# A change to a kernel

A Trainium2 kernel in Tile for eight cores. Each change is traced through the code before it is run; then its result is given, and at the end why.

## The inputs

From the reference program:

~~~python
D_MODEL = 1024
BATCH = 1
SEQ = 512
DEPTH = 1
N_MEM = 256
XATTN_HEADS = 4
XATTN_HEAD_DIM = D_MODEL // XATTN_HEADS
D_FF = 2816
GLA_HEADS = 4
GLA_DK = 64
GLA_DV = 128
GLA_KEY_W = GLA_HEADS * GLA_DK
GLA_VAL_W = GLA_HEADS * GLA_DV
GATE_RANK = 16
GATE_TAU = 16.0
CHUNK = 64
CONV_W = 512
CONV_K = 3
D_MIX = GLA_VAL_W + CONV_W
EPS = 1e-6
IN_SPLITS = (GLA_KEY_W, GLA_KEY_W, GLA_VAL_W, GLA_VAL_W, GATE_RANK, GATE_RANK,
             CONV_W, CONV_W, CONV_W)
D_IN = sum(IN_SPLITS)
kernel_name = "hybrid_gla_shortconv_macaron_memxattn"
_drawn_inputs = setup_float32
def setup_float32(seed: int = 0) -> dict:
    key = jax.random.key(0)
    ks = iter(jax.random.split(key, 40))
    def dense(shape, fan_in):
        return jax.random.normal(next(ks), shape, jnp.float32) * (fan_in ** -0.5)
    def gain(shape):
        return 1.0 + 0.02 * jax.random.normal(next(ks), shape, jnp.float32)
    def small(shape, scale=0.02, offset=0.0):
        return offset + scale * jax.random.normal(next(ks), shape, jnp.float32)
    L = DEPTH
    return {
        "x": jax.random.normal(next(ks), (BATCH, SEQ, D_MODEL), jnp.float32),
        "mem": jax.random.normal(next(ks), (BATCH, N_MEM, D_MODEL), jnp.float32),
        "ffn1_norm": gain((L, D_MODEL)),
        "ffn1_w_gate": dense((L, D_MODEL, D_FF), D_MODEL),
        "ffn1_w_up": dense((L, D_MODEL, D_FF), D_MODEL),
        "ffn1_w_down": dense((L, D_FF, D_MODEL), D_FF),
        "mix_norm": gain((L, D_MODEL)),
        "w_in": dense((L, D_MODEL, D_IN), D_MODEL),
        "gate_fwd_w": dense((L, GATE_RANK, GLA_KEY_W), GATE_RANK),
        "gate_fwd_b": small((L, GLA_KEY_W), 0.5, 1.0),
        "gate_bwd_w": dense((L, GATE_RANK, GLA_KEY_W), GATE_RANK),
        "gate_bwd_b": small((L, GLA_KEY_W), 0.5, 1.0),
        "gla_norm": gain((L, GLA_VAL_W)),
        "conv_w": dense((L, CONV_K, CONV_W), CONV_K),
        "conv_b": small((L, CONV_W)),
        "w_out": dense((L, D_MIX, D_MODEL), D_MIX),
        "xattn_norm": gain((L, D_MODEL)),
        "mem_norm": gain((L, D_MODEL)),
        "xattn_w_q": dense((L, D_MODEL, D_MODEL), D_MODEL),
        "xattn_w_kv": dense((L, D_MODEL, 2 * D_MODEL), D_MODEL),
        "xattn_w_o": dense((L, D_MODEL, D_MODEL), D_MODEL),
        "ffn2_norm": gain((L, D_MODEL)),
        "ffn2_w_gate": dense((L, D_MODEL, D_FF), D_MODEL),
        "ffn2_w_up": dense((L, D_MODEL, D_FF), D_MODEL),
        "ffn2_w_down": dense((L, D_FF, D_MODEL), D_FF),
        "final_norm": gain((D_MODEL,)),
    }
def setup_float32(seed=0):
    import zlib
    import numpy as np
    out = dict(_drawn_inputs(seed))
    spreads = {}
    factors = {'ffn1_norm': 4.826,
     'gate_bwd_w': 2.696,
     'gla_norm': 8.0,
     'conv_b': 5.562,
     'xattn_norm': 8.0,
     'mem_norm': 8.0,
     'ffn2_norm': 8.0,
     'final_norm': 2.805}
    for name, (base, spread) in spreads.items():
        noise = np.random.default_rng([zlib.crc32(name.encode()), seed]).standard_normal(out[name].shape)
        drawn = base * np.exp(spread * noise) if base else spread * noise
        out[name] = __import__('jax').numpy.asarray(drawn.astype(out[name].dtype))
    for name, factor in factors.items():
        out[name] = (out[name] * factor).astype(out[name].dtype)
    return out
def setup_inputs():
    return {k: jnp.asarray(v).astype(jnp.bfloat16) for k, v in setup_float32(0).items()}
~~~

## The kernel

This version passes the check below. Parts that the changes do not touch are left out, as marked.

~~~python
import concourse.bass as bass
import concourse.masks as masks
from concourse import mybir
BF = mybir.dt.bfloat16
F32 = mybir.dt.float32
HF = mybir.dt.float16
AF = mybir.ActivationFunctionType
OP = mybir.AluOpType
GROUP = [list(range(8))]
EPS = 1e-6
XS = 1.0 / 16
NB, BT = 2, 256
FT = [(0, 128), (128, 128), (256, 96)]
def input_shard_spec():
    a = ("core_a", "core_b", "hbm")
    h = ("core_a", "core_b")
    return {
        "ffn1_w_gate": (None, None, a), "ffn1_w_up": (None, None, a), "ffn1_w_down": (None, None, a),
        "ffn2_w_gate": (None, None, a), "ffn2_w_up": (None, None, a), "ffn2_w_down": (None, None, a),
        "mix_norm": (None, a), "xattn_norm": (None, a), "ffn2_norm": (None, a), "final_norm": (a,),
        "gate_fwd_w": (None, None, h), "gate_bwd_w": (None, None, h),
        "gate_fwd_b": (None, h), "gate_bwd_b": (None, h),
        "gla_norm": (None, a), "conv_w": (None, None, a), "conv_b": (None, a),
        "w_out": (None, None, a), "xattn_w_q": (None, None, h), "xattn_w_o": (None, h, None),
    }
def kernel(tc, ins, outs):
    nc = tc.nc
    ET = mybir.EngineType
    with (
        tc.sbuf_pool(name="w", bufs=1) as wp,
        tc.sbuf_pool(name="t", bufs=2) as tp,
        tc.psum_pool(name="pa", bufs=6) as pa,
        tc.psum_pool(name="pb", bufs=2) as pb,
    ):
        with tc.manual_schedule(engines={ET.PE, ET.DVE, ET.Activation, ET.Pool, ET.SP}):
            _body(tc, nc, ins, outs, wp, tp, pa, pb)
def _body(tc, nc, ins, outs, wp, tp, pa, pb):
    V, S, P, G, Q = nc.vector, nc.scalar, nc.tensor, nc.gpsimd, nc.sync
    mm = P.matmul
    def W(shape, dt, name, tag=None, bufs=None):
        return wp.tile(shape, dt, name=name, tag=tag or name, bufs=bufs)
    def PA(name="pa"):
        return pa.tile([128, 512], F32, name=name, tag="pa")
    def PB(name="pb"):
        return pb.tile([128, 512], F32, name=name, tag="pb")
    def PBh(name="pbh"):
        return pb.tile([128, 1024], HF, name=name, tag="pb")
    def PAb(name="pab"):
        return pa.tile([128, 1024], BF, name=name, tag="pa")
    def PBb(name="pbb"):
        return pb.tile([128, 1024], BF, name=name, tag="pb")
# ... lines 52 to 58 left out
    S.dma_start(out=rows8[:], in_=ins["ffn1_norm"][0].rearrange("(k p) -> k p", p=128))
    S.preload_act_table_set("natural_log_exp_and_others")
    xn = [W([128, 2, 2, 512], BF, f"xn{b}") for b in range(NB)]
    xsrc = ins["x"][0].rearrange("(t p) d -> p t d", p=128)
    wgu = [[W([128, 8, 352], BF, f"w{c}0", f"w{c}") for c in "gu"]]
    wdn = [W([128, 24, 128], BF, "wdn0", "wdn")]
    def ld_gu(i, k):
        for c in range(2):
            ld_g(i, c, k)
    def ld_g(i, c, k):
        src = ins[f"ffn{i + 1}_w_{'up' if c else 'gate'}"][0].rearrange("(k p) n -> p k n", p=128)
        Q.dma_start(out=wgu[i][c][:, k:k + 4, :], in_=src[:, k:k + 4, :])
    def ld_dn(i):
        src = ins[f"ffn{i + 1}_w_down"][0].rearrange("(r q) n -> q r n", q=352)
        s01 = src[0:256].rearrange("(p f) r n -> p r f n", f=2)
        Q.dma_start(out=wdn[i][:, 0:16, :].rearrange("p (r f) n -> p r f n", f=2), in_=s01)
        Q.dma_start(out=wdn[i][0:96, 16:24, :], in_=src[256:352, :, :])
    for h in range(2):
        Q.dma_start(out=xn[0][:, h, :, :], in_=xsrc[:, 0:2, h * 512:(h + 1) * 512])
# ... lines 78 to 92 left out
    def ld(dst, off, n):
        Q.dma_start(out=wi[:, :, dst:dst + n], in_=win[:, :, bass.ds(off, n)])
# ... lines 95 to 105 left out
    def pool_vectors():
        for i, nm in ((16, "mix_norm"), (17, "xattn_norm"), (18, "ffn2_norm")):
            G.dma_start(out=rows[i:i + 1, :], in_=ins[nm][:, :])
        G.dma_start(out=rows[19:20, :], in_=ins["final_norm"].rearrange("(a b) -> a b", a=1))
        G.dma_start(out=rows[21:22, 0:64], in_=ins["gla_norm"][:, :])
        G.dma_start(out=rows[21:22, 64:128], in_=ins["conv_b"][:, :])
    def mix_loads():
        V.memset(wi[0:1, 0, 128:129], 0.0)
        ld(128, hd * 64, 64)
        ld(192, 2592 + pid * 64, 64)
        ld(0, 1024 + pid * 64, 64)
        ld(64, 2080 + pid * 64, 64)
# ... lines 118 to 121 left out
    def late_loads():
        V.memset(wkv[0:1, 0, 0:1], 0.0)
        kvs = ins["xattn_w_kv"][0].rearrange("(k p) n -> p k n", p=128)
        Q.dma_start(out=wkv[:, :, 0:256], in_=kvs[:, :, bass.ds(hd * 256, 256)])
        Q.dma_start(out=wkv[:, :, 256:512], in_=kvs[:, :, bass.ds(1024 + hd * 256, 256)])
    def later_loads():
        for i in range(2):
            Q.dma_start(out=wout[64 * i:64 * i + 64, :, :],
                        in_=ins["w_out"][0, 512 * i:512 * i + 512, :].rearrange("(r p) n -> p r n", p=64))
        Q.dma_start(out=wq[:], in_=ins["xattn_w_q"][0].rearrange("(k p) n -> p k n", p=128))
        Q.dma_start(out=wo[:], in_=ins["xattn_w_o"][0].rearrange("(c p) n -> p c n", p=128))
    pidp = P.partition_id()
    jp = pidp % 2
    jv = V.partition_id() % 2
    ones = W([128, 128], BF, "ones")
    V.memset(ones[:], 1.0)
    mhalf = W([128, 2], F32, "mhalf")
    V.memset(mhalf[:], -0.5)
    quarter = W([8, 1], BF, "quarter")
    V.memset(quarter[:], XS * XS / 1024)
    onesh = W([128, 128], HF, "onesh")
    V.memset(onesh[:], 1.0)
    eps = W([128, 1], F32, "eps")
    V.memset(eps[:], EPS)
    epsx = W([128, 1], F32, "epsx")
    V.memset(epsx[:], EPS * XS * XS)
    c40 = W([128, 1], F32, "c40")
    V.memset(c40[:], 40.0)
    leig = W([128, 1], F32, "leig")
    V.memset(leig[:], -2.0794415416798357)
    ident = W([128, 128], HF, "ident")
    V.tensor_copy(ident[:], identb[:])
    carry = W([128, BT], F32, "carry")
    G.memset(carry[:], 1.0)
    G.memset(carry[:].rearrange("p (c t) -> p c t", t=64)[:, :, 0:1], 0.0)
    msk = W([128, 2, 128], BF, "msk")
    G.memset(msk[:], 1.0)
    G.affine_select(out=msk[:, 0, :], in_=msk[:, 0, :], compare_op=OP.is_ge, fill=0.0, base=0,
                    pattern=[[1, 128]], channel_multiplier=-1)
    G.affine_select(out=msk[:, 1, :], in_=msk[:, 1, :], compare_op=OP.is_ge, fill=0.0, base=0,
                    pattern=[[-1, 128]], channel_multiplier=1)
    G.memset(msk[0:64, 0, 64:128], 0.0)
    G.memset(msk[64:128, 1, 0:64], 0.0)
    g8 = W([128, 8], F32, "g8")
    gc = W([128, 32], F32, "gc")
    g8m = W([128, 8], F32, "g8m")
    gx = W([128, 4], F32, "gx")
    gx0 = W([128, 1], F32, "gx0")
    g3h = W([128, 1], F32, "g3h")
    xg3 = [W([128, BT], F32, f"xg3{b}") for b in range(NB)]
    def columns_first():
        ps = PBb()
        P.transpose(ps[:, 0:8], rows8[:], identb[0:8, 0:8])
        V.tensor_scalar(out=g8[:], in0=ps[:, 0:8], scalar1=XS, scalar2=None, op0=OP.mult)
    def columns_rest():
        ps = PBb()
        P.transpose(ps[:, 0:32], rows[:, :], identb[0:32, 0:32])
        V.tensor_copy(gc[:], ps[:, 0:32])
        V.tensor_scalar(out=gx[:], in0=gc[:, 16:20], scalar1=XS, scalar2=None, op0=OP.mult)
        V.tensor_scalar(out=gx0[:], in0=gc[:, 16:17], scalar1=0.5, scalar2=None, op0=OP.mult)
        V.tensor_scalar(out=g3h[:], in0=gc[:, 19:20], scalar1=0.5, scalar2=None, op0=OP.mult)
        V.tensor_scalar(out=g8m[:], in0=gc[:, 8:16], scalar1=XS, scalar2=None, op0=OP.mult)
    actg = [[W([m, 8, BT], HF, f"actg{f}{b}") for f, (o, m) in enumerate(FT)] for b in range(NB)]
    mixg = [W([128, 8, BT], HF, f"mixg{b}") for b in range(NB)]
    every = [[W([128, 8, BT], HF, f"ev{s}{b}") for b in range(NB)] for s in range(2)]
    ev8 = [[W([8, BT], BF, f"evq{s}{b}") for b in range(NB)] for s in range(2)]
    every += every
    ev8 += ev8
    evl = [[every[1][b][:].rearrange("p r f -> p (r f)")[:, t * 1024:(t + 1) * 1024].rearrange("p (r f) -> p r f", r=8)
            for t in range(2)] for b in range(NB)]
    evql = [[W([8, 128], BF, f"evql{b}{t}") for t in range(2)] for b in range(NB)]
    vwog = W([128, 8, 128], HF, "vwog")
    flat = lambda ll: [t[:] for l in ll for t in l]
    xT = [W([128, 8, BT], HF, f"xT{b}") for b in range(NB)]
    memT = W([128, 8, 256], HF, "memT")
    xres = [[W([128, BT], F32, f"xres{s}{b}", f"xres{b}", 2) for b in range(NB)] for s in range(4)]
    bc = {}
    col = {}
    def turn(src, h, ps):
        for k in range(4):
            for i in range(2):
                P.transpose(ps[:, (2 * k + i) * 128:(2 * k + i + 1) * 128], src[:, h, i, k * 128:(k + 1) * 128], identb[:])
        return ps
    def turned(ps, dst, g, h, act=False):
        if act:
            for k in range(4):
                S.activation(out=dst[:, 4 * h + k, :], in_=ps[:, k * BT:(k + 1) * BT], func=AF.Copy, scale=g[:, 4 * h + k:4 * h + k + 1])
            return
        V.tensor_tensor(out=dst[:, 4 * h:4 * h + 4, :], in0=ps[:].rearrange("p (k t) -> p k t", k=4),
                        in1=g[:, 4 * h:4 * h + 4].unsqueeze(2).to_broadcast([128, 4, BT]), op=OP.mult)
    def row_sums(src, t, ss):
        junk = tp.tile([128, 2, 512], BF, name="junk", tag="junk", bufs=1)
        S.activation(out=junk[:], in_=src[:, :, t, :], func=AF.Square, accum_out=ss[:, t % 2:t % 2 + 1])
    def rstd16(key, ss):
        l = tp.tile([128, 2], F32, name="ssl")
        S.activation(out=l[:], in_=ss[:], func=AF.Ln, scale=XS * XS / 1024, bias=epsx[:])
        c = W([128, 2], F32, f"col{key}")
        S.activation(out=c[:], in_=l[:], func=AF.Exp, scale=-0.5)
        col[key] = c
        return c
    dgs = {}
    def diag(key):
        dg = dgs[key] = tp.tile([128, 2, 128], HF, name="dg")
        for t in range(2):
            V.tensor_scalar(out=dg[:, t, :], in0=ident[:], scalar1=col[key][:, t:t + 1], scalar2=None, op0=OP.mult)
    def col_to_rows(key, name=None):
        ps = PB("bcx")
        mm(ps[:, 0:BT], onesh[:], dgs[key][:].rearrange("p a b -> p (a b)"), start=True, stop=True)
        bc[key] = W([128, BT], F32, f"bc{key}") if name is None else W([128, BT], F32, name[0], name[1], bufs=name[2])
        S.copy(bc[key][:], ps[:, 0:BT])
    def residual_T():
        ps = PBb("res")
        off = (pidp // 4) * 1024 + (pidp % 4) * 128
        for b in range(NB):
            for t in range(2):
                P.transpose(ps[:, (2 * b + t) * 128:(2 * b + t + 1) * 128], xn[b][:].rearrange("p h t d -> p (h t d)")[:, bass.ds(off + t * 512, 128)], identb[:])
        return ps
    with tc.collective(
        replica_groups=GROUP, sems=26,
        shared_outs=flat(actg) + [t[:] for t in mixg] + flat(every[0:2]) + flat(ev8[0:2]) + flat(evql) + [vwog[:]],
    ) as cc:
        nsem = [0]
        def send(dst, src, repeat, group=None):
            if group is None:
                group = [1]
            if len(group) == 1:
                group += [cc.sems[nsem[0]], 0]
                nsem[0] += 1
            group[2] += cc.remote_dma_broadcast_einops(dst, src, remote_sem=group[1], repeat=repeat)
            group.append(dst)
            if len(group) == 3 + group[0]:
                cc.wait_inc(group[1], group[2], acquire=group[3:])
        def gu_mm(i, rhs, f, c, ps, ks):
            o, m = FT[f]
            for k in ks:
                mm(ps[:m, 0:BT], wgu[i][c][:, k, f:256:2] if f < 2 else wgu[i][c][:, k, 256:352], rhs[:, k, :], start=k == 0, stop=k == 7)
        def gu_sil(f, pg, r):
            o, m = FT[f]
            gs = tp.tile([128, BT], F32, name="gs")
            V.tensor_tensor(out=gs[:m], in0=pg[:m, 0:BT], in1=r[:m, :], op=OP.mult)
            sil = tp.tile([128, BT], HF, name="sil")
            S.activation(out=sil[:m], in_=gs[:m], func=AF.Silu)
            return sil
        def gu_fin(b, f, sil, pu, group):
            o, m = FT[f]
            act = tp.tile([128, BT], HF, name="act", bufs=4)
            V.scalar_tensor_tensor(out=act[:m], in0=pu[:m, 0:BT], scalar=XS, in1=sil[:m], op0=OP.mult, op1=OP.mult)
            send(actg[b][f][:], act[:m], "R p f -> S p R f", group)
        def gu_act(b, f, pg, pu, r, group):
            gu_fin(b, f, gu_sil(f, pg, r), pu, group)
        def gu(i, b, rhs, r, groups, fs=range(3)):
            for f in fs:
                pg, pu = PA("pg"), PA("pu")
                gu_mm(i, rhs, f, 0, pg, range(8))
                gu_mm(i, rhs, f, 1, pu, range(8))
                gu_act(b, f, pg, pu, r, groups[f])
        def down_mm(i, b, ps, fs=range(3), c0=0, c1=BT, Rs=range(8)):
            for f in fs:
                o, m = FT[f]
                for R in Rs:
                    mm(ps[:, c0:c1], wdn[i][:m, 2 * R + f if f < 2 else 16 + R, :], actg[b][f][:, R, c0:c1],
                       start=f == 0 and R == 0, stop=f == 2 and R == 7)
            return ps
        xg = {}
        def gained(s, b):
            t = xg[(s, b)] = tp.tile([128, BT], F32, name="xg", bufs=2)
            V.tensor_scalar(out=t[:], in0=xres[s][b][:], scalar1=gx[:, s:s + 1], scalar2=None, op0=OP.mult)
        def update(s, b, ps, scale, r, mid=None, late=False):
            y = ps[:, 0:BT]
            if r is not None:
                t = tp.tile([128, BT], F32, name="ybc")
                V.tensor_tensor(out=t[:], in0=y, in1=r[:], op=OP.mult)
                y = t[:]
            pay = tp.tile([128, BT], HF, name="pay")
            V.scalar_tensor_tensor(out=pay[:], in0=y, scalar=gx[:, s:s + 1] if scale == 1.0 else gx0[:], in1=xg[(s, b)][:], op0=OP.mult, op1=OP.add)
            pair = [2] if s == 0 or s == 2 and b == 0 else None
            send(every[s][b][:], pay[:], "R p f -> S p R f", pair)
            xnew = xres[s + 1][b]
            V.scalar_tensor_tensor(out=xnew[:], in0=y, scalar=scale, in1=xres[s][b][:], op0=OP.mult, op1=OP.add)
            sq = tp.tile([128, BT], BF, name="sq")
            if late:
                mid()
            S.activation(out=sq[:], in_=xnew[:], func=AF.Square)
            if mid is not None and not late:
                mid()
            pq = PB("ssq")
            mm(pq[0:1, 0:BT], ones[:, 0:1], sq[:], start=True, stop=True)
            sqr = tp.tile([1, BT], BF, name="sqr")
            V.tensor_copy(sqr[:], pq[0:1, 0:BT])
            send(ev8[s][b][:], sqr[:], "R p f -> S (R p) f", pair)
        def last(b, t, ps, r, mids, end):
            sl = slice(t * 128, t * 128 + 128)
            y = tp.tile([128, 128], F32, name="ybc", tag="ybcl")
            V.tensor_tensor(out=y[:], in0=ps[:, sl], in1=r[:, sl], op=OP.mult)
            xgo = tp.tile([128, 128], HF, name="xgo")
            xnew = tp.tile([128, 128], F32, name="xlast")
            def pre():
                V.scalar_tensor_tensor(out=xgo[:], in0=y[:], scalar=g3h[:], in1=xg3[b][:, sl], op0=OP.mult, op1=OP.add)
            if not end:
                pre()
            V.scalar_tensor_tensor(out=xnew[:], in0=y[:], scalar=0.5 / XS, in1=xres[3][b][:, sl], op0=OP.mult, op1=OP.add)
            if end:
                pre()
            sq = tp.tile([128, 128], BF, name="sql")
            S.activation(out=sq[:], in_=xnew[:], func=AF.Square)
            if end:
                pq = PB("ssq")
                mm(pq[0:1, 0:128], ones[:, 0:1], sq[:], start=True, stop=True)
                sqr = tp.tile([1, 128], BF, name="sqrl")
                V.tensor_copy(sqr[:], pq[0:1, 0:128])
                send(evql[b][t][:], sqr[:], "R p f -> S (R p) f")
                pt = PBh()
                P.transpose(pt[:, 0:128], xgo[:], ident[:])
                pay = tp.tile([128, 128], HF, name="payl")
                V.tensor_copy(pay[:], pt[:, 0:128])
                send(evl[b][t][:], pay[:], "R p f -> S p R f")
                for m in mids:
                    m()
                return
            mids[0]()
            pt = PBh()
            P.transpose(pt[:, 0:128], xgo[:], ident[:])
            pay = tp.tile([128, 128], HF, name="payl")
            V.tensor_copy(pay[:], pt[:, 0:128])
            pair = [2]
            send(evl[b][t][:], pay[:], "R p f -> S p R f", pair)
            mids[1]()
            pq = PB("ssq")
            mm(pq[0:1, 0:128], ones[:, 0:1], sq[:], start=True, stop=True)
            sqr = tp.tile([1, 128], BF, name="sqrl")
            V.tensor_copy(sqr[:], pq[0:1, 0:128])
            send(evql[b][t][:], sqr[:], "R p f -> S (R p) f", pair)
            mids[2]()
        fc = {}
        def final_c(b, t):
            ps = PB("rmsc")
            mm(ps[:, 0:1], evql[b][t][:], ones[0:8, 0:1], start=True, stop=True)
            l = tp.tile([128, 1], F32, name="rcl1")
            S.activation(out=l[:], in_=ps[:, 0:1], func=AF.Ln, scale=XS * XS / 1024, bias=epsx[:])
            c = fc[(b, t)] = tp.tile([128, 1], F32, name="rcf", bufs=4)
            S.activation(out=c[:], in_=l[:], func=AF.Exp, scale=-0.5)
        def final(b, t, n):
            c = fc[(b, t)]
            ot = tp.tile([128, 8, 128], BF, name="ot", bufs=4)
            src = evl[b][t]
            V.tensor_scalar(out=ot[:, 0:n, :], in0=src[:, 0:n, :], scalar1=c[:], scalar2=None, op0=OP.mult)
            if n < 8:
                S.activation(out=ot[:, n:8, :], in_=src[:, n:8, :], func=AF.Copy, scale=c[:])
            Q.dma_start(out=outs[0][0, b * BT + t * 128:b * BT + (t + 1) * 128, :], in_=ot[:].rearrange("p r d -> p (r d)"))
        def rms_rows(s, b):
            ps = PB("rms")
            mm(ps[:, 0:BT], ones[0:8, :], ev8[s][b][:], start=True, stop=True)
            l = tp.tile([128, BT], F32, name="rl")
            S.activation(out=l[:], in_=ps[:, 0:BT], func=AF.Ln, scale=XS * XS / 1024, bias=epsx[:])
            r = W([128, BT], F32, f"bc{s}{b}", f"bcs{b}", 2)
            S.activation(out=r[:], in_=l[:], func=AF.Exp, scale=-0.5)
            return r
        def rms_pool(s, b):
            ps = PB("rmsc")
            for t in range(2):
                mm(ps[:, t:t + 1], ev8[s][b][:, t * 128:(t + 1) * 128], quarter[:], start=True, stop=True)
            l = tp.tile([128, 2], F32, name="rcl")
            V.tensor_scalar(out=l[:], in0=ps[:, 0:2], scalar1=EPS * XS * XS, scalar2=None, op0=OP.add)
            c = col[(s, b)] = W([128, 2], F32, f"rc{s}{b}")
            G.tensor_tensor(out=c[:], in0=l[:], in1=mhalf[:], op=OP.pow)
        def rms_cols(s, b):
            ps = PB("rmsc")
            for t in range(2):
                mm(ps[:, t:t + 1], ev8[s][b][:, t * 128:(t + 1) * 128], ones[0:8, 0:1], start=True, stop=True)
            l = tp.tile([128, 2], F32, name="rcl")
            S.activation(out=l[:], in_=ps[:, 0:2], func=AF.Ln, scale=XS * XS / 1024, bias=epsx[:])
            c = W([128, 2], F32, f"rc{s}{b}")
            S.activation(out=c[:], in_=l[:], func=AF.Exp, scale=-0.5)
            return c
        sall = W([128, 8, 128], BF, "sall")
        G.memset(sall[:, 0, :], 0.0)
        qf = W([128, 512], BF, "qf")
        qb = W([128, 512], BF, "qb")
        G.memset(qf[64:128, :], 0.0)
        G.memset(qb[0:64, :], 0.0)
        kin = W([128, 512], BF, "kin")
        dec = W([128, 8], F32, "dec")
        decs = W([128, 8], F32, "decs")
        vt = W([128, 4, 128], HF, "vt")
        u = W([128, 514], HF, "u")
        G.memset(u[64:128, 0:1], 0.0)
        G.memset(u[64:128, 513:514], 0.0)
        pkn = W([128, 512], HF, "pkn")
        kTzs = [W([128, 2, 2, 128], BF, f"kTz{b}") for b in range(NB)]
        for b in range(NB):
            G.memset(kTzs[b][:], 0.0)
        rsl = W([128, 512], HF, "rsl")
        attm = W([128, 4, 2, 128], BF, "attm")
        mix = W([128, 512], HF, "mix")
        dcw = W([128, 3, 128], BF, "dcw")
        G.memset(u[0:64, :], 0.0)
        G.memset(dcw[:], 0.0)
        pool_vectors()
        dS = {}
        mx_ = {0: {}, 1: {}}
        def proj(ps, b, c, m, ks=range(8)):
            for k in ks:
                mm(ps[:m, 0:BT], wi[:, k, c:c + m], every[0][b][:, k, :], start=k == 0, stop=k == 7)
        def mix_vz(b):
            d = mx_[b]
            pv = d["pv"] = PA("pv")
            for t in range(2):
                for k in range(8):
                    mm(pv[:, t * 160:(t + 1) * 160], every[0][b][:, k, t * 128:(t + 1) * 128], wi[:, k, 384:544], start=k == 0, stop=k == 7)
        def mix_zs(b):
            d = mx_[b]
            pv = d["pv"]
            zs = d["zs"] = tp.tile([128, 2, 32], HF, name="zs")
            V.tensor_tensor(out=zs[:], in0=pv[:, 0:320].rearrange("p (t n) -> p t n", t=2)[:, :, 0:32],
                            in1=d["col"][:].unsqueeze(2).to_broadcast([128, 2, 32]), op=OP.mult)
        def mix_zT(b):
            d = mx_[b]
            pz = PBh("pz")
            for t in range(2):
                P.transpose(pz[0:32, t * 128:(t + 1) * 128], d["zs"][:, t, :], ident[:])
            d["zT"] = tp.tile([32, BT], HF, name="zT")
            V.tensor_copy(d["zT"][:], pz[0:32, 0:BT])
        def mix_rows(b):
            mx_[b]["bc"] = rms_rows(0, b)
        def mix_k(b, mids):
            d = mx_[b]
            pk = d["pk"] = PA("pk")
            proj(pk, b, 256, 128, range(2))
            mids[0]()
            proj(pk, b, 256, 128, range(2, 5))
            mids[1]()
            proj(pk, b, 256, 128, range(5, 8))
        def mix_pkn(b):
            d = mx_[b]
            V.tensor_tensor(out=pkn[:, b * BT:b * BT + BT], in0=d["pk"][:, 0:BT], in1=d["bc"][:], op=OP.mult)
        def mix_gate(b):
            d = mx_[b]
            pG = PB("pG")
            mm(pG[:, 0:BT], wg2[:, 0, :], d["zT"][:], start=True, stop=False)
            mm(pG[:, 0:BT], wg2[:, 1, :], d["zT"][:, ::-1], start=False, stop=True)
            gb = gc[:, 20:21]
            e1 = tp.tile([128, BT], F32, name="e1")
            S.activation(out=e1[:], in_=pG[:, 0:BT], func=AF.Abs, bias=gb)
            S.activation(out=e1[:], in_=e1[:], func=AF.Exp, scale=-1.0)
            S.activation(out=e1[:], in_=e1[:], func=AF.Ln, bias=1.0)
            d["e1"], d["pG"] = e1, pG
        def mix_g1(b):
            d = mx_[b]
            g1 = d["g1"] = tp.tile([128, BT], F32, name="g1")
            V.tensor_scalar(out=g1[:], in0=d["pG"][:, 0:BT], scalar1=gc[:, 20:21], scalar2=0.0, op0=OP.add, op1=OP.min)
        def mix_scan(b, mid=None):
            d = mx_[b]
            g1 = d["g1"]
            V.tensor_tensor(out=g1[:], in0=g1[:], in1=d["e1"][:], op=OP.subtract)
            if mid is not None:
                mid()
            cum = d["cum"] = tp.tile([128, BT], F32, name="cum")
            V.tensor_tensor_scan(out=cum[:], data0=carry[:], data1=g1[:], initial=0.0, op0=OP.mult, op1=OP.add)
        def mix_em(b):
            d = mx_[b]
            em = d["em"] = tp.tile([128, BT], F32, name="em")
            S.activation(out=em[:], in_=d["cum"][:], func=AF.Exp, scale=-1.0 / 16)
            cch = d["cum"][:].rearrange("p (c t) -> p c t", t=64)
            S.activation(out=dec[0:64, 4 * b:4 * b + 4], in_=cch[0:64, :, 63], func=AF.Exp, scale=1.0 / 16)
            S.activation(out=dec[64:128, 4 * b:4 * b + 4], in_=cch[64:128, ::-1, 63], func=AF.Exp, scale=1.0 / 16)
        def mix_decs(b):
            G.tensor_copy(decs[0:64, 4 * b:4 * b + 4], dec[0:64, 4 * b:4 * b + 4])
            G.tensor_copy(decs[64:128, 4 - 4 * b:8 - 4 * b], dec[64:128, 4 * b:4 * b + 4][:, ::-1])
        def mix_ep(b):
            d = mx_[b]
            ep = d["ep"] = tp.tile([128, BT], F32, name="ep")
            S.activation(out=ep[:], in_=d["cum"][:], func=AF.Exp, scale=1.0 / 16, bias=leig[:])
        def mix_kin(b):
            d = mx_[b]
            cols = slice(b * BT, b * BT + BT)
            em = d["em"]
            G.tensor_tensor(out=kin[0:64, cols], in0=pkn[0:64, cols], in1=em[0:64, :], op=OP.mult)
            V.tensor_tensor(out=kin[64:128, cols], in0=pkn[0:64, cols], in1=em[64:128, ::-1], op=OP.mult)
        def mix_kst(b):
            d = mx_[b]
            cols = slice(b * BT, b * BT + BT)
            kst = d["kst"] = tp.tile([128, 4, 64], BF, name="kst")
            V.tensor_tensor(out=kst[:], in0=kin[:, cols].rearrange("p (c t) -> p c t", t=64),
                            in1=dec[:, 4 * b:4 * b + 4].unsqueeze(2).to_broadcast([128, 4, 64]), op=OP.mult)
        def mix_q(b):
            d = mx_[b]
            d["pq"] = PA("pq")
            proj(d["pq"], b, 128, 128)
        def mix_pqn(b):
            d = mx_[b]
            pq = d["pq"]
            d["pqn"] = tp.tile([128, BT], HF, name="pqn")
            V.tensor_tensor(out=d["pqn"][:], in0=pq[:, 0:BT], in1=d["bc"][:], op=OP.mult)
        def mix_qin(b):
            d = mx_[b]
            cols = slice(b * BT, b * BT + BT)
            G.tensor_tensor(out=qf[0:64, cols], in0=d["pqn"][0:64, :], in1=d["ep"][0:64, :], op=OP.mult)
            V.tensor_tensor(out=qb[64:128, cols], in0=d["pqn"][0:64, :], in1=d["ep"][64:128, ::-1], op=OP.mult)
        def mix_col(b):
            mx_[b]["col"] = rms_cols(0, b)
        def mix_vt(b):
            d = mx_[b]
            c, pv = d["col"], d["pv"]
            for t in range(2):
                n = 2 * b + t
                S.activation(out=vt[:, n, :], in_=pv[:, t * 160 + 32:(t + 1) * 160], func=AF.Copy, scale=c[:, t:t + 1])
        def mix_kT(b):
            d = mx_[b]
            pt = PBb("pt")
            for t in range(2):
                P.transpose(pt[:, t * 128:(t + 1) * 128], d["kst"][:, 2 * t:2 * t + 2, :].rearrange("p a b -> p (a b)"), identb[:])
            kTz = d["kT"] = kTzs[b]
            for e in range(2):
                sl = slice(64 * e, 64 * e + 64)
                S.copy(kTz[sl, :, e, :], pt[sl, 0:256].rearrange("p (t k) -> p t k", t=2))
        def mix_dS(b):
            d = mx_[b]
            for n in range(4 * b, 4 * b + 4):
                t, e = n % 4 // 2, n % 2
                for lanes, i in ((slice(0, 64), n), (slice(64, 128), 7 - n)):
                    if i // 4 not in dS:
                        dS[i // 4] = PA("pS")
                    mm(dS[i // 4][lanes, i % 4 * 128:(i % 4 + 1) * 128], d["kT"][:, t, e, lanes], vt[:, 2 * b + t, :], start=True, stop=True)
        def mix_att(b):
            d = mx_[b]
            pat = PA("pat")
            for e, qx in ((0, qf), (1, qb)):
                for t in range(2):
                    sl = slice(b * BT + t * 128, b * BT + (t + 1) * 128)
                    mm(pat[:, (2 * t + e) * 128:(2 * t + e + 1) * 128], kin[:, sl], qx[:, sl], start=True, stop=True)
            d["pat"] = pat
        def mix_attm(b):
            pat = mx_[b]["pat"]
            V.tensor_tensor(out=attm[:, 2 * b:2 * b + 2, :, :], in0=pat[:].rearrange("p (t e c) -> p t e c", t=2, e=2),
                            in1=msk[:].unsqueeze(1).to_broadcast([128, 2, 2, 128]), op=OP.mult)
        def mix_r(b):
            d = mx_[b]
            c0 = b * BT
            cols = slice(c0, c0 + BT)
            pr = d["pr"] = PA("pr")
            proj(pr, b, 0, 128)
        def mix_rcg(b):
            d = mx_[b]
            pr = d["pr"]
            c0 = b * BT
            rcg = d["rcg"] = tp.tile([128, BT], HF, name="rcg")
            V.tensor_tensor(out=rcg[:], in0=pr[:, 0:BT], in1=d["bc"][:], op=OP.mult)
        def mix_ucg(b):
            d, c0 = mx_[b], b * BT
            G.tensor_tensor(out=u[64:128, 1 + c0:1 + c0 + BT], in0=d["rcg"][64:128, :], in1=d["pqn"][64:128, :], op=OP.mult)
        def mix_clamp(b):
            rcg = mx_[b]["rcg"]
            e2 = mx_[b]["e2"] = tp.tile([64, BT], F32, name="e2")
            S.activation(out=e2[:], in_=rcg[0:64, :], func=AF.Relu, bias=c40[0:64, :])
        def mix_silu(b):
            rcg, e2 = mx_[b]["rcg"], mx_[b]["e2"]
            S.activation(out=e2[:], in_=e2[:], func=AF.Exp, scale=-1.0, bias=c40[0:64, :])
            S.activation(out=e2[:], in_=e2[:], func=AF.Ln, bias=1.0)
            e3 = tp.tile([64, BT], HF, name="e3")
            S.activation(out=e3[:], in_=e2[:], func=AF.Exp, scale=-1.0)
            mx_[b]["e3"] = e3
        def mix_rsl(b):
            rcg, e3 = mx_[b]["rcg"], mx_[b]["e3"]
            G.tensor_tensor(out=rsl[0:64, b * BT:b * BT + BT], in0=rcg[0:64, :], in1=e3[:], op=OP.mult)
        def states(lo, hi):
            for i in range(lo, hi):
                V.scalar_tensor_tensor(out=sall[:, i + 1, :], in0=sall[:, i, :], scalar=decs[:, i:i + 1],
                                       in1=dS[i // 4][:, i % 4 * 128:(i % 4 + 1) * 128], op0=OP.mult, op1=OP.add)
        def conv_w():
            for i in range(3):
                V.tensor_scalar(out=dcw[64:128, i, 64:128], in0=identb[64:128, 64:128], scalar1=gc[64:128, 22 + i:23 + i], scalar2=None, op0=OP.mult)
        def conv():
            pc = PB("pc")
            for i in range(3):
                mm(pc[:], dcw[:, i, :], u[:, i:i + 512], start=i == 0, stop=i == 2)
            V.scalar_tensor_tensor(out=mix[64:128, :], in0=pc[64:128, :], scalar=gc[64:128, 21:22], in1=pkn[64:128, :], op0=OP.add, op1=OP.mult)
        def mix_av(b):
            d = mx_[b]
            po = d["po"] = PA("po")
            for t in range(2):
                n = 2 * b + t
                o = po[:, t * 128:(t + 1) * 128]
                mm(o, vt[:, n, :], attm[:, n, 0, :], start=t == 0, stop=False)
                mm(o, vt[:, n, :], attm[:, n, 1, :], start=False, stop=False)
        def mix_as(b):
            po = mx_[b]["po"]
            for t in range(2):
                n = 2 * b + t
                for e in range(2):
                    ch = 2 * n + e
                    oc = po[:, t * 128 + e * 64:t * 128 + (e + 1) * 64]
                    sl = slice(ch * 64, (ch + 1) * 64)
                    mm(oc, sall[:, ch, :], qf[:, sl], start=False, stop=False)
                    mm(oc, sall[:, 7 - ch, :], qb[:, sl], start=False, stop=t == 1 and e == 1)
        def mix_sq(b):
            d = mx_[b]
            d["sqo"] = tp.tile([128, BT], BF, name="sqo")
            S.activation(out=d["sqo"][:], in_=d["po"][:, 0:BT], func=AF.Square)
        def mix_pn(b):
            d = mx_[b]
            pn = d["pn"] = PB("pn")
            mm(pn[:, 0:BT], ones[:], d["sqo"][:], start=True, stop=True)
        def mix_a1(b):
            d = mx_[b]
            a1 = d["a1"] = tp.tile([64, BT], F32, name="a1")
            V.scalar_tensor_tensor(out=a1[:], in0=d["po"][0:64, 0:BT], scalar=gc[0:64, 21:22], in1=rsl[0:64, b * BT:b * BT + BT], op0=OP.mult, op1=OP.mult)
        def mix_norm(b):
            d = mx_[b]
            c0 = b * BT
            l = tp.tile([128, BT], F32, name="rl")
            S.activation(out=l[0:64, :], in_=d["pn"][0:64, 0:BT], func=AF.Ln, scale=1.0 / 128, bias=eps[0:64, :])
            S.activation(out=l[0:64, :], in_=l[0:64, :], func=AF.Exp, scale=-0.5)
            V.tensor_tensor(out=mix[0:64, c0:c0 + BT], in0=d["a1"][:], in1=l[0:64, :], op=OP.mult)
            send(mixg[b][:], mix[:, c0:c0 + BT], "R p f -> S p R f")
        def mix_out(b):
            ps = PA("pw")
            for R in range(8):
                mm(ps[:, 0:BT], wout[:, R, :], mixg[b][:, R, :], start=R == 0, stop=R == 7)
            return ps
        kTm = W([128, 2, 256], HF, "kTm")
        vTm = W([128, 2, 128], HF, "vTm")
        vwo = xT[1][:, 0:4, :].rearrange("p a b -> p (a b)").rearrange("p (s n) -> p s n", s=8)
        def mem_rms():
            ss = W([128, 2], F32, "ssm")
            for t in range(2):
                row_sums(memn, t, ss)
            rstd16("m", ss)
        def mem_k(c):
            ps = PB("pkm") if c else PA("pkm")
            for k in range(8):
                mm(ps[:, 0:256], wkv[:, k, c * 128:(c + 1) * 128], memT[:, k, :], start=k == 0, stop=k == 7)
            return lambda: V.scalar_tensor_tensor(out=kTm[:, c, :], in0=ps[:, 0:256], scalar=1.0 / 16, in1=bc["m"][:], op0=OP.mult, op1=OP.mult)
        def mem_v():
            ps = PA("pvm")
            for c in range(2):
                for k in range(8):
                    mm(ps[:, c * 128:(c + 1) * 128], wkv[:, k, 256 + c * 128:256 + (c + 1) * 128], memT[:, k, bass.ds(jp * 128, 128)], start=k == 0, stop=k == 7)
            return ps
        def mem_vT(ps):
            V.tensor_tensor(out=vTm[:], in0=ps[:, 0:256].rearrange("p (c m) -> p c m", c=2),
                            in1=bc["m"][:, bass.ds(jv * 128, 128)].unsqueeze(1).to_broadcast([128, 2, 128]), op=OP.mult)
        def mem_vo():
            pss = []
            for n in range(2):
                ps = PA("pvo")
                for c in range(2):
                    mm(ps[:], vTm[:, c, :], wo[:, c, n * 512:(n + 1) * 512], start=c == 0, stop=c == 1)
                pss.append(ps)
            return pss
        def mem_vo_out(pss):
            S.copy(vwo[:, 0:4, :].rearrange("p s n -> p (s n)"), pss[0][:])
            S.copy(vwo[:, 4:8, :].rearrange("p s n -> p (s n)"), pss[1][:])
        def mem_vo_send():
            sem = cc.sems[nsem[0]]
            nsem[0] += 1
            inc = cc.remote_dma_broadcast_einops(vwog[:], vwo[:], remote_sem=sem, rearrange="R p S n -> S p R n")
            cc.wait_inc(sem, inc, acquire=[vwog[:]])
        xa = {0: {}, 1: {}}
        wqT = memn[:].rearrange("p h t d -> p (h t d)").rearrange("p (c i) -> p c i", c=2)
        wqk = xT[0]
        def wq_T(c):
            ps = PAb("pwqT")
            for k in range(8):
                P.transpose(ps[:, k * 128:(k + 1) * 128], wq[:, k, c * 128:(c + 1) * 128], identb[:])
            return ps
        def wq_k(n):
            ps = PA("pwqk")
            for k in range(2):
                for c in range(2):
                    mm(ps[:, k * 256:(k + 1) * 256], wqT[:, c, (2 * n + k) * 128:(2 * n + k + 1) * 128], kTm[:, c, :], start=c == 0, stop=c == 1)
            return ps
        def wq_k_out(n, ps, act):
            (S.copy if act else V.tensor_copy)(wqk[:, 2 * n:2 * n + 2, :].rearrange("p k m -> p (k m)"), ps[:])
        def xa_rc(b):
            ps = PB("rmsx")
            mm(ps[:, 0:1], ev8[1][b][:, bass.ds(jp * 128, 128)], ones[0:8, 0:1], start=True, stop=True)
            l = tp.tile([128, 1], F32, name="rxl")
            S.activation(out=l[:], in_=ps[:, 0:1], func=AF.Ln, scale=XS * XS / 1024, bias=epsx[:])
            c = xa[b]["rc"] = tp.tile([128, 1], F32, name="rx")
            S.activation(out=c[:], in_=l[:], func=AF.Exp, scale=-0.5)
        def xa_s(b, mid=lambda: None):
            d = xa[b]
            psc = PA("psc")
            for k in range(8):
                mm(psc[:, 0:256], every[1][b][:, k, bass.ds(jp * 128, 128)], wqk[:, k, :], start=k == 0, stop=k == 7)
            mid()
            mx = tp.tile([128, 1], F32, name="mx")
            V.reduce_max(mx[:], psc[:, 0:256], axis=mybir.AxisListType.X, negate=True)
            V.tensor_tensor(out=mx[:], in0=mx[:], in1=d["rc"][:], op=OP.mult)
            d["pr"] = tp.tile([128, 256], HF, name="pr")
            d["sm"] = tp.tile([128, 1], F32, name="sm")
            S.activation(out=d["pr"][:], in_=psc[:, 0:256], func=AF.Exp, scale=d["rc"][:], bias=mx[:], accum_out=d["sm"][:])
        def xa_p(b):
            d = xa[b]
            V.reciprocal(d["sm"][:], d["sm"][:])
            V.tensor_scalar(out=d["pr"][:], in0=d["pr"][:], scalar1=d["sm"][:], scalar2=None, op0=OP.mult)
        def xa_v(b):
            d = xa[b]
            pt = PBh("pt2")
            for c in range(2):
                P.transpose(pt[:, c * 128:(c + 1) * 128], d["pr"][:, c * 128:(c + 1) * 128], ident[:])
            pT = d["pT"] = tp.tile([128, 2, 128], HF, name="pT")
            V.tensor_copy(pT[:].rearrange("p a b -> p (a b)"), pt[:, 0:256])
        def xa_send(b):
            send(mixg[b][:], xa[b]["pT"][:].rearrange("p c t -> p (c t)"), "R p f -> S p R f")
        def xa_out(b):
            ps = PA("px")
            for h in range(4):
                for c in range(2):
                    mm(ps[:, 0:BT], vwog[:, 2 * h + c, :], mixg[b][:, 2 * h:2 * h + 2, c * 128:(c + 1) * 128],
                       start=h == 0 and c == 0, stop=h == 3 and c == 1)
            return ps
        def heat(n):
            wps = PA("warm")
            for i in range(n):
                mm(wps[:, 0:256], warm[:, 0:128], warm[:], start=True, stop=True)
        heat(7)
        ssx = [W([128, 2], F32, f"ssx{b}") for b in range(NB)]
        p0 = turn(xn[0], 0, PBb())
        columns_first()
# ... lines 742 to 745 left out
        turned(p1, xT[0], g8, 1)
        for b in range(NB):
            row_sums(xn[b], 0, ssx[b])
            row_sums(xn[b], 1, ssx[b])
# ... lines 750 to 777 left out
        gu(0, 1, xT[1], bc["x1"], grp, (0,))
        for b in range(NB):
            V.tensor_copy(xres[0][b][:], pres[:, b * BT:(b + 1) * BT])
        gu(0, 1, xT[1], bc["x1"], grp, (1,))
# ... lines 782 to 789 left out
        down_mm(0, 0, pd0)
        update(0, 0, pd0, 0.5 / XS, bc["x0"], lambda: down_mm(0, 1, pd1, (0, 1)))
        turned(turn(memn, 1, PAb()), memT, g8m, 1, True)
        turned(turn(memn, 0, PAb()), memT, g8m, 0)
        down_mm(0, 1, pd1, (2,))
        mix_col(0)
        update(0, 1, pd1, 0.5 / XS, bc["x1"], lambda: (mix_vz(0), mix_zs(0), mix_rows(0)))
        mix_k(0, (lambda: mix_zT(0), lambda: mix_gate(0)))
        mix_loads()
        late_loads()
# ... lines 800 to 807 left out
        mix_vz(1)
        mix_scan(0, lambda: mix_zs(1))
        mix_rows(1)
        mix_em(0)
        mix_k(1, (lambda: (mix_zT(1), mix_kin(0), mix_decs(0), mix_kst(0)), lambda: (mix_gate(1), mix_g1(1))))
        mix_pkn(1)
        mix_vt(0)
# ... lines 815 to 886 left out
        def mid1():
            wq_k_out(1, k1, False)
            wq_k_out(2, k2, True)
            k3.append(wq_k(3))
        update(1, 1, pw1, 1.0, None, mid1)
        wq_k_out(3, k3[0], True)
        pw0 = mix_out(0)
        update(1, 0, pw0, 1.0, None, lambda: (xa_rc(1), xa_s(1)))
        xa_p(1)
        heat(8)
# ... lines 897 to 904 left out
        xa_p(0)
        update(2, 1, px1, 1.0, None, lambda: (xa_v(0), heat(4)))
        xa_send(0)
        heat(6)
        pg, pu = PA("pg"), PA("pu")
        gu_mm(1, every[2][1], 0, 0, pg, range(8))
        r1 = rms_rows(2, 1)
        S.preload_act_table_set("silu_and_others")
        gu_mm(1, every[2][1], 0, 1, pu, range(8))
        grp = [[3]] * 3
        px0 = xa_out(0)
        sil = gu_sil(0, pg, r1)
        pu0 = pu
        pg, pu = PA("pg"), PA("pu")
        def mid2():
            gu_mm(1, every[2][1], 1, 0, pg, range(8))
            gu_mm(1, every[2][1], 1, 1, pu, range(4))
        update(2, 0, px0, 1.0, None, mid2)
        gu_fin(1, 0, sil, pu0, grp[0])
        gu_mm(1, every[2][1], 1, 1, pu, range(4, 8))
        gu_act(1, 1, pg, pu, r1, grp[1])
        wdn.append(W([128, 24, 128], BF, "wdn1", "wdn"))
        V.memset(wdn[1][0:1, 0, 0:1], 0.0)
        ld_dn(1)
        pg, pu = PA("pg"), PA("pu")
        gu_mm(1, every[2][1], 2, 0, pg, range(8))
        gu_mm(1, every[2][1], 2, 1, pu, range(8))
        rms_pool(2, 0)
        gu_act(1, 2, pg, pu, r1, grp[2])
        diag((2, 0))
        for b in range(NB):
            V.tensor_scalar(out=xg3[b][:], in0=xres[3][b][:], scalar1=gx[:, 3:4], scalar2=None, op0=OP.mult)
        pg, pu = PA("pg"), PA("pu")
        gu_mm(1, every[2][0], 0, 0, pg, range(8))
        gu_mm(1, every[2][0], 0, 1, pu, range(8))
        col_to_rows((2, 0), ("bc20", "bcs0", 2))
        r0 = bc[(2, 0)]
        grp = [[3]] * 3
        gu_act(0, 0, pg, pu, r0, grp[0])
        gu(1, 0, every[2][0], r0, grp, (1, 2))
        S.preload_act_table_set("natural_log_exp_and_others")
        parts = [(b, t) for b in (1, 0) for t in range(2)]
        pds = [down_mm(1, 1, PA("pd"), c0=0, c1=128)]
        def next_down(i, fs, Rs=range(8)):
            if i < 4:
                b, t = parts[i]
                if len(pds) == i:
                    pds.append(PA("pd"))
                down_mm(1, b, pds[i], fs, t * 128, t * 128 + 128, Rs)
        for i, (b, t) in enumerate(parts):
            if i == 2:
                final_c(*parts[0])
            last(b, t, pds[i], r1 if b else r0, (
                lambda: (next_down(i + 1, (0, 1)), final(*parts[0], 5) if i == 2 else None),
                lambda: (next_down(i + 1, (2,), range(4)), final(*parts[1], 5) if i == 3 else None),
                lambda: (final_c(*parts[1]) if i == 2 else None, next_down(i + 1, (2,), range(4, 8)))), i == 3)
        final_c(*parts[2])
        final(*parts[2], 5)
        final_c(*parts[3])
        final(*parts[3], 6)
~~~

## The check

Each version is built for the chip and then run in the instruction-level simulator with its race detector on. The run must end, and the outputs must be finite and agree with the reference within bounds. A version can fail by a data race, a semaphore race, a deadlock, NaN or inf, wrong values, a read of memory that it has not written, or a refusal by the build. The simulator fills memory that was never written with NaN and refuses most reads of bytes that still belong to an earlier tile. Tile gives a tile its slot at its first write; tiles of one tag take their slots in the order in which the code first writes them, while other ready work may be reordered; a deadlock over slots is found when the kernel is built.

## Change 1, to the kernel above

~~~diff
--- before.py
+++ after.py
@@ -187,9 +187,9 @@
     ev8 = [[W([8, BT], BF, f"evq{s}{b}") for b in range(NB)] for s in range(2)]
     every += every
     ev8 += ev8
-    evl = [[every[1][b][:].rearrange("p r f -> p (r f)")[:, t * 1024:(t + 1) * 1024].rearrange("p (r f) -> p r f", r=8)
-            for t in range(2)] for b in range(NB)]
-    evql = [[W([8, 128], BF, f"evql{b}{t}") for t in range(2)] for b in range(NB)]
+    evl = [[buf[:].rearrange("p r f -> p (r f)")[:, 0:8 * 130].rearrange("p (r f) -> p r f", r=8)
+            for buf in (every[1][b], mixg[b])] for b in range(NB)]
+    evss = W([128, 8, 1], F32, "evss")
     vwog = W([128, 8, 128], HF, "vwog")
     flat = lambda ll: [t[:] for l in ll for t in l]
     xT = [W([128, 8, BT], HF, f"xT{b}") for b in range(NB)]
@@ -238,7 +238,7 @@
         return ps
     with tc.collective(
         replica_groups=GROUP, sems=26,
-        shared_outs=flat(actg) + [t[:] for t in mixg] + flat(every[0:2]) + flat(ev8[0:2]) + flat(evql) + [vwog[:]],
+        shared_outs=flat(actg) + [t[:] for t in mixg] + flat(every[0:2]) + flat(ev8[0:2]) + [evss[:], vwog[:]],
     ) as cc:
         nsem = [0]
         def send(dst, src, repeat, group=None):
@@ -324,49 +324,46 @@
                 pre()
             sq = tp.tile([128, 128], BF, name="sql")
             S.activation(out=sq[:], in_=xnew[:], func=AF.Square)
-            if end:
-                pq = PB("ssq")
-                mm(pq[0:1, 0:128], ones[:, 0:1], sq[:], start=True, stop=True)
-                sqr = tp.tile([1, 128], BF, name="sqrl")
-                V.tensor_copy(sqr[:], pq[0:1, 0:128])
-                send(evql[b][t][:], sqr[:], "R p f -> S (R p) f")
+            pay = tp.tile([128, 130], HF, name="payl")
+            ssq = pay[:, 128:130].bitcast(F32)
+            def turn_pay():
                 pt = PBh()
                 P.transpose(pt[:, 0:128], xgo[:], ident[:])
-                pay = tp.tile([128, 128], HF, name="payl")
-                V.tensor_copy(pay[:], pt[:, 0:128])
-                send(evl[b][t][:], pay[:], "R p f -> S p R f")
-                for m in mids:
-                    m()
+                V.tensor_copy(pay[:, 0:128], pt[:, 0:128])
+            def sums():
+                pq = PB("ssq")
+                mm(pq[:, 0:1], sq[:], ones[:, 0:1], start=True, stop=True)
+                V.tensor_copy(ssq, pq[:, 0:1])
+            mids[0]()
+            if end:
+                sums()
+                send(evss[:], ssq, "R p f -> S p R f")
+                turn_pay()
+                send(evl[b][t][:, :, 0:128], pay[:, 0:128], "R p f -> S p R f")
                 return
-            mids[0]()
-            pt = PBh()
-            P.transpose(pt[:, 0:128], xgo[:], ident[:])
-            pay = tp.tile([128, 128], HF, name="payl")
-            V.tensor_copy(pay[:], pt[:, 0:128])
-            pair = [2]
-            send(evl[b][t][:], pay[:], "R p f -> S p R f", pair)
+            turn_pay()
             mids[1]()
-            pq = PB("ssq")
-            mm(pq[0:1, 0:128], ones[:, 0:1], sq[:], start=True, stop=True)
-            sqr = tp.tile([1, 128], BF, name="sqrl")
-            V.tensor_copy(sqr[:], pq[0:1, 0:128])
-            send(evql[b][t][:], sqr[:], "R p f -> S (R p) f", pair)
+            sums()
+            send(evl[b][t].bitcast(F32), pay[:].bitcast(F32), "R p f -> S p R f")
             mids[2]()
         fc = {}
-        def final_c(b, t):
-            ps = PB("rmsc")
-            mm(ps[:, 0:1], evql[b][t][:], ones[0:8, 0:1], start=True, stop=True)
+        def final_c(b, t, ss=None):
+            if ss is None:
+                ss = evl[b][t].bitcast(F32)[:, :, 64]
+            j = tp.tile([128, 8], F32, name="ssj")
+            ps = tp.tile([128, 1], F32, name="sst")
+            S.activation(out=j[:], in_=ss, func=AF.Copy, accum_out=ps[:])
             l = tp.tile([128, 1], F32, name="rcl1")
-            S.activation(out=l[:], in_=ps[:, 0:1], func=AF.Ln, scale=XS * XS / 1024, bias=epsx[:])
+            S.activation(out=l[:], in_=ps[:], func=AF.Ln, scale=XS * XS / 1024, bias=epsx[:])
             c = fc[(b, t)] = tp.tile([128, 1], F32, name="rcf", bufs=4)
             S.activation(out=c[:], in_=l[:], func=AF.Exp, scale=-0.5)
         def final(b, t, n):
             c = fc[(b, t)]
             ot = tp.tile([128, 8, 128], BF, name="ot", bufs=4)
             src = evl[b][t]
-            V.tensor_scalar(out=ot[:, 0:n, :], in0=src[:, 0:n, :], scalar1=c[:], scalar2=None, op0=OP.mult)
+            V.tensor_scalar(out=ot[:, 0:n, :], in0=src[:, 0:n, 0:128], scalar1=c[:], scalar2=None, op0=OP.mult)
             if n < 8:
-                S.activation(out=ot[:, n:8, :], in_=src[:, n:8, :], func=AF.Copy, scale=c[:])
+                S.activation(out=ot[:, n:8, :], in_=src[:, n:8, 0:128], func=AF.Copy, scale=c[:])
             Q.dma_start(out=outs[0][0, b * BT + t * 128:b * BT + (t + 1) * 128, :], in_=ot[:].rearrange("p r d -> p (r d)"))
         def rms_rows(s, b):
             ps = PB("rms")
@@ -956,9 +953,10 @@
                 final_c(*parts[0])
             last(b, t, pds[i], r1 if b else r0, (
                 lambda: (next_down(i + 1, (0, 1)), final(*parts[0], 5) if i == 2 else None),
-                lambda: (next_down(i + 1, (2,), range(4)), final(*parts[1], 5) if i == 3 else None),
+                lambda: next_down(i + 1, (2,), range(4)),
                 lambda: (final_c(*parts[1]) if i == 2 else None, next_down(i + 1, (2,), range(4, 8)))), i == 3)
+        final(*parts[1], 5)
         final_c(*parts[2])
-        final(*parts[2], 5)
-        final_c(*parts[3])
+        final(*parts[2], 7)
+        final_c(*parts[3], evss[:, :, 0])
         final(*parts[3], 6)
~~~

### Trace

1. The diff, hunk by hunk.
 - Hunk 1: `evl[b][0]` becomes the first 8*130 halves of `every[1][b]`, and `evl[b][1]` the first 8*130 halves of `mixg[b]`. The four `evql` tiles go. `evss` [128, 8, 1] F32 is new.
 - Hunk 2: `shared_outs` drops `evql` and adds `evss[:]`.
 - Hunk 3, `last`: `pay` grows to [128, 130] HF with `ssq` as its last two halves seen as one F32. The matmul for the sums is turned round. Three parts send one F32 message; the end part sends `evss` and 128 columns of `evl` separately.
 - Hunk 3, `final_c`: the PE sum over `evql` becomes a ScalarE Copy with `accum_out`; tags `ssj` and `sst` are new.
 - Hunk 3, `final`: reads columns 0:128.
 - Hunk 4: `final(*parts[1], 5)` moves behind the loop, `final(*parts[2])` takes n = 7, and the last `final_c` takes `evss[:, :, 0]`.

2. Geometry of the views. `every[1][b]` and `mixg[b]` are [128, 8, 256] HF, 2048 halves a partition. The slice 0:1040 fits. As r = 8, f = 130, the row pitch is 260 bytes. The F32 view has 65 words a row, and 260 is a multiple of 4. Row 7 ends at byte 2080 of 4096. `mixg` is created on the line before `every`, so the name exists. `pay[:, 128:130]` starts at byte 256, so the F32 operand is aligned as the Trainium skill's SBUF page requires.

3. Does the new orientation give the right sum? `mm(pq[:, 0:1], sq[:], ones[:, 0:1])` computes `sq.T @ ones`: K = 128 features, M = 128 tokens, N = 1, so one sum per token on its partition. Both operands are BF, the output is F32 in PSUM, and start and stop are set. `pt` is `xgo` transposed, also with tokens on partitions. Row and sum therefore travel together, and core R lands in row R on every receiver. Summing eight rows gives the sum over 1024 features, with the same Ln scale `XS * XS / 1024` and bias `epsx`. `evl...bitcast(F32)[:, :, 64]` is word 64, byte 256 of a row, which is where `ssq` sits. The sum even stays in F32, where the old one was rounded to BF.

4. Is all of `pay` written before the F32 send? In parts 0 to 2 `turn_pay()` writes halves 0:128 and `sums()` writes 128:130; the send follows both in code. In the end part `ssq` is written, then sent; then 0:128 is written and sent. The later write touches other bytes than the pending `ssq` read. Pairs of finite fp16 values read as F32 cannot form inf or NaN, since an all-ones F32 exponent needs an all-ones fp16 exponent in the upper half. Nothing reads halves 128:130 as fp16: `final` takes 0:128 and the end part sends only 0:128.

5. Reuse of `mixg[1]` for part (1, 1): can another core write it while this core still reads the attention probabilities? The last reader is `xa_out(1)`, which makes `px1`. `update(2, 1, px1, ...)` builds `pay` from that PSUM and sends `every[2][1]`. A sender of part (1, 1) has first run `gu_mm(1, every[2][1], ...)`, whose `rhs[:, k, :]` for k = 0..7 needs all eight cores' payloads, acquired through `wait_inc`. So each core's read of `mixg[1]` precedes its payload, which precedes any final write. The older writes are covered too: `xa_out(1)` reads all eight rows of `mixg[1]`, so they had landed there.

6. Reuse of `mixg[0]` for part (0, 1): `px0 = xa_out(0)` feeds `update(2, 0, px0, ...)`, whose send fills `every[2][0]`. The sender's part (0, 1) depends on `down_mm(1, 0)` over `actg[0]`, computed from `every[2][0]` with all eight rows. The same chain closes it.

7. `every[1][b]` for the t = 0 parts: the visible readers are `xa_s(b)`, whose probabilities go out in `xa_send` and come back into `xa_out(b)` on the same core before its `update(2, b)`. `every[3]` is an alias, but no `update(3, ...)` is called. The region grew from 2048 to 2080 bytes, yet t = 1 no longer uses this buffer, so the parts do not overlap. The printed lines name no other late reader of either buffer; lines 897 to 904 are left out, and they precede the `update(2, 1)` send.

8. Semaphores. Before: three paired sends with one semaphore each, and two at the end, five in all. Now: one each for three parts, and two at the end, again five. With `group=None`, `send` makes `[1, sem, 0]`, adds the increment, appends dst, reaches length 4 = 3 + 1, and waits. No semaphore serves two messages.

9. The loop by hand. i = 0: `mids[0]` issues `next_down(1, (0, 1))`, then transpose, `next_down(1, (2,), 0..3)`, sums, send, and R 4..7. i = 2: `final_c(parts[0])` waits for messages all cores sent at i = 0; `mids[0]` runs `final(parts[0], 5)`; after the send `mids[2]` runs `final_c(parts[1])`. i = 3: `next_down(4)` does nothing and the conditional is None, so the `mids[1]` and `mids[2]` left uncalled at the end drop no work. `final(parts[1])` now comes after the loop with `fc` set at i = 2. Every wait concerns a message sent earlier in the program, so no cross-core cycle forms.

10. Are the new operands legal? `accum_out` goes to an F32 [128, 1] tile. The Copy reads F32 SBUF with step 65 or 1, shape [128, 8], matching `j`. The Trainium skill's activation-table page has the accumulator add fp32 results along the free dim, and its ScalarE page puts copy in every table set, so the loaded Ln/Exp set serves. `evss` rows are 4 bytes, small for a DMA but element-aligned; the skill states a speed cost below 512 bytes. Each core writes its own word.

11. Slots and space. `payl` gains 4 bytes a buffer, and `ssj`, `sst` and `evss` are tiny; `evql` and `sqrl` are removed, so SBUF shrinks. PB loses the `rmsc` use in `final_c`; the remaining `pb` tiles are each read on DVE shortly after. `ot` and `rcf` keep four buffers for four parts. Of the new tiles only `evss` has no local writer; the remote send at i = 3 writes it and its own wait acquires it before `final_c(*parts[3], evss[:, :, 0])`.

12. Weighing. The riskiest new access is the remote write into `mixg[b]`; `update(2, b, px, ...)` with the all-row read of `every[2][b]` orders it behind `xa_out(b)`. Remaining doubt lies in the builder's treatment of the bitcast views and of Copy with an accumulator, which nothing printed contradicts. The forecast is a pass.

Verdict before the run: it passes the check (chance of passing: 82 in 100).

### Result

The version passed the check.

## Why change 1 passed

A near version produced NaN or inf:

~~~text
concourse.bass_interp.WorkerFailure: Worker process crashed during simulation: 1 (exit code 1), 3 (exit code 1), 4 (exit code 1), 5 (exit code 1), 6 (exit code 1), 7 (exit code 1)
Worker 1 raised bass_rust.NonfiniteError: payl_1467 has 5 nan elements, 0.030048076923076924%
(The other workers' errors are in this exception's `raised`, and on stderr.)
~~~

From that version to this one:

~~~diff
--- before.py
+++ after.py
@@ -345,5 +345,5 @@
             mids[1]()
             sums()
-            send(evl[b][t], pay[:], "R p f -> S p R f")
+            send(evl[b][t].bitcast(F32), pay[:].bitcast(F32), "R p f -> S p R f")
             mids[2]()
         fc = {}
~~~

The weakest place is the payload that carries two types in one tile. `pay` is an HF tile [128, 130], and `ssq = pay[:, 128:130].bitcast(F32)` puts the 32 bits of a square sum into its last two halves. Read as fp16, the low half of that sum is arbitrary mantissa, so its five exponent bits are sometimes all ones.

The near version sent `pay[:]` as HF. Its message, `payl_1467 has 5 nan elements, 0.030048076923076924%`, fits: 5 of 128 × 130 = 16640 elements. That the five lie in column 128 is likely, not printed; the sums would have to be enormous for the high half to look like that.

The passing version sends `send(evl[b][t].bitcast(F32), pay[:].bitcast(F32), ...)`. The sum is then a proper F32 word. A data word made of two finite fp16 values cannot be inf or NaN, since an all-ones F32 exponent needs the five exponent bits of the upper half all ones. The end part sends `pay[:, 0:128]` and `ssq` separately, and `final` reads only `0:128`, so no printed line reads the sum as fp16.

The rule comes from the message and the repair together: the percentage counts 16640 fp16 elements, and the same bytes pass when read as F32, so the simulator tests the elements in the dtype of the access. The bytes moved are the same either way.

On a chip. No chip run of this version is shown, and a pass in the simulator leaves that open.

The trace in hindsight. The forecast was right. Step 4 decided it: it tested the F32 view of fp16 pairs and found no reader of halves 128:130 as fp16.

Step 11 is false in "the remaining `pb` tiles are each read on DVE": `bcx` is read by `S.copy` and `rms` by `S.activation`. Step 8 is wrong in "and waits": `cc.wait_inc` here declares the count, and this core's later accesses to the acquired buffers wait for it. The recount of the other numbers holds: 1040 of 2048 halves, rows of 260 bytes, word 64 for the sum, five semaphores before and after.

Steps 5 and 7 lean on `px1` coming from `xa_out(1)`, whose call is in left-out lines. The result settles step 12's doubt about the builder's treatment of the bitcast views and of Copy with `accum_out`, for this build and simulator.

To carry over. When a change packs an F32 value into an fp16 tile, check the dtype of every access that covers its bytes, sends included: the wide view is safe over finite fp16 pairs, while the narrow view can show the F32 bits as NaN.
